# A change to a kernel

A Trainium2 kernel in Tile. Each change is traced through the code before it is run; then its result is given, and at the end why.

## The inputs

From the reference program:

~~~python
D_MODEL = 1024
BATCH = 1
SEQ = 2048
DEPTH = 1
CHUNK = 64
N_META = 16
META_PAD = CHUNK - N_META
GDN_HEADS = 8
GDN_DK = 128
GDN_DV = 128
GDN_CONV = 4
GDN_QK_W = GDN_HEADS * GDN_DK
GDN_V_W = GDN_HEADS * GDN_DV
SWA_HEADS = 16
SWA_KV_HEADS = 4
SWA_GROUPS = SWA_HEADS // SWA_KV_HEADS
SWA_HD = 64
SWA_Q_W = SWA_HEADS * SWA_HD
SWA_KV_W = SWA_KV_HEADS * SWA_HD
WINDOW = 128
WINDOW_CHUNKS = WINDOW // CHUNK
N_BRANCH = 2
IN_WIDTHS = (GDN_QK_W, GDN_QK_W, GDN_V_W, GDN_V_W, GDN_HEADS, GDN_HEADS,
             SWA_Q_W, SWA_KV_W, SWA_KV_W, SWA_Q_W, D_MODEL, D_MODEL)
IN_VALUE_SEGMENTS = (2, 8)
DEEPNORM_ALPHA = (2.0 * DEPTH) ** 0.25
DEEPNORM_BETA = (8.0 * DEPTH) ** -0.25
LN_EPS = 1e-5
RMS_EPS = 1e-6
L2_EPS = 1e-6
kernel_name = "hybrid_gdn_swa_sink_alibi_metatoken_deepnorm"
_drawn_inputs = setup_inputs
def setup_inputs(seed: int = 0) -> dict:
    key = jax.random.key(seed)
    ks = jax.random.split(key, 16)
    f32 = jnp.float32
    x = jax.random.normal(ks[0], (BATCH, SEQ, D_MODEL), f32)
    meta_tokens = jax.random.normal(ks[1], (N_META, D_MODEL), f32)
    seg_keys = jax.random.split(ks[2], len(IN_WIDTHS))
    segs = []
    for i, (sk, wd) in enumerate(zip(seg_keys, IN_WIDTHS)):
        scale = D_MODEL ** -0.5 * (DEEPNORM_BETA if i in IN_VALUE_SEGMENTS else 1.0)
        segs.append(jax.random.normal(sk, (DEPTH, D_MODEL, wd), f32) * scale)
    w_in = jnp.concatenate(segs, axis=2)
    b_gate = 0.01 * jax.random.normal(ks[3], (DEPTH, N_BRANCH * D_MODEL), f32)
    conv_w = jax.random.normal(ks[4], (DEPTH, GDN_CONV, 2 * GDN_QK_W + GDN_V_W), f32) * (GDN_CONV ** -0.5)
    a_log = jnp.log(jax.random.uniform(ks[5], (DEPTH, GDN_HEADS), f32, minval=1.0, maxval=16.0))
    dt = jnp.exp(jax.random.uniform(ks[6], (DEPTH, GDN_HEADS), f32,
                                    minval=math.log(1e-3), maxval=math.log(1e-1)))
    dt_bias = dt + jnp.log(-jnp.expm1(-dt))
    gdn_norm_w = 1.0 + 0.02 * jax.random.normal(ks[7], (DEPTH, GDN_DV), f32)
    sinks = jax.random.normal(ks[8], (DEPTH, SWA_HEADS), f32)
    w_proj_a = jax.random.normal(ks[9], (DEPTH, GDN_V_W, D_MODEL), f32) * (GDN_V_W ** -0.5 * DEEPNORM_BETA)
    w_proj_b = jax.random.normal(ks[10], (DEPTH, SWA_Q_W, D_MODEL), f32) * (SWA_Q_W ** -0.5 * DEEPNORM_BETA)
    w_out = jax.random.normal(ks[11], (DEPTH, D_MODEL, D_MODEL), f32) * (D_MODEL ** -0.5 * DEEPNORM_BETA)
    ln_w = 1.0 + 0.02 * jax.random.normal(ks[12], (DEPTH, D_MODEL), f32)
    ln_b = 0.02 * jax.random.normal(ks[13], (DEPTH, D_MODEL), f32)
    return {"x": x, "meta_tokens": meta_tokens, "w_in": w_in, "b_gate": b_gate,
            "conv_w": conv_w, "a_log": a_log, "dt_bias": dt_bias, "gdn_norm_w": gdn_norm_w,
            "sinks": sinks, "w_proj_a": w_proj_a, "w_proj_b": w_proj_b, "w_out": w_out,
            "ln_w": ln_w, "ln_b": ln_b}
def setup_inputs(seed=0):
    import zlib
    import numpy as np
    out = dict(_drawn_inputs(seed))
    spreads = {}
    factors = {'meta_tokens': 8.0,
     'b_gate': 23.773,
     'a_log': 3.05,
     'gdn_norm_w': 48.491,
     'sinks': 8.0,
     'w_proj_b': 3.788,
     'ln_w': 8.35,
     'ln_b': 7.935}
    for name, (base, spread) in spreads.items():
        noise = np.random.default_rng([zlib.crc32(name.encode()), seed]).standard_normal(out[name].shape)
        drawn = base * np.exp(spread * noise) if base else spread * noise
        out[name] = __import__('jax').numpy.asarray(drawn.astype(out[name].dtype))
    for name, factor in factors.items():
        out[name] = (out[name] * factor).astype(out[name].dtype)
    return out
~~~

## The kernel

This version passes the check below. Parts that the changes do not touch are left out, as marked.

~~~python
import heapq
import math
from contextlib import ExitStack
import numpy as np
import concourse.bass as bass
import concourse.tile as tile
from concourse import mybir
from concourse._compat import with_exitstack
F32 = mybir.dt.float32
F32R = mybir.dt.float32r
BF16 = mybir.dt.bfloat16
I32 = mybir.dt.int32
# ... lines 13 to 15 left out
P = 128
D = 1024
SEQ = 2048
TB = 512
NK = 8
NC4 = TB // P
NM = 16
NH = 8
KV = 4
ALPHA = 2.0 ** 0.25
LN_EPS = 1e-5
# ... lines 27 to 35 left out
def weight_order(nblk):
# ... lines 37 to 41 left out
    for b in range(nblk):
# ... lines 43 to 52 left out
        for kv in range(1, KV):
# ... lines 54 to 62 left out
        r += [("wo", i) for i in range(8)]
    return r, pool
@with_exitstack
def hybrid_kernel(
# ... lines 67 to 70 left out
    xmT: bass.AP,
    wfm: bass.AP,
    wtm: bass.AP,
    wo: bass.AP,
    convw: bass.AP,
    alog: bass.AP,
    dtb: bass.AP,
    gnw: bass.AP,
    sinks: bass.AP,
    bgate: bass.AP,
    lnw: bass.AP,
    lnb: bass.AP,
    cmat: bass.AP,
    xinit: bass.AP,
    xminit: bass.AP,
    swab: bass.AP,
    mdist: bass.AP,
    slope: bass.AP,
    out_: bass.AP,
):
    nc = tc.nc
    ctx.enter_context(tc.manual_schedule())
    V, A, G, T, SY = nc.vector, nc.scalar, nc.gpsimd, nc.tensor, nc.sync
    seq = xtok.shape[0]
    nblk = seq // TB
    cp = ctx.enter_context(tc.tile_pool(name="cp", bufs=1))
    wp = ctx.enter_context(tc.tile_pool(name="wp", bufs=2))
# ... lines 98 to 100 left out
    tp = ctx.enter_context(tc.tile_pool(name="tp", bufs=2))
    pa = ctx.enter_context(tc.tile_pool(name="pa", bufs=4, space=bass.MemoryType.PSUM))
# ... lines 103 to 106 left out
    def nm(s):
        cnt[0] += 1
        return f"{s}_{cnt[0]}"
    def g4(shape, dt=F32):
        return gp.tile(shape, dt, tag="g", name=nm("g"))
    def y4(shape, dt=F32):
        return gp.tile(shape, dt, tag="g", name=nm("y"))
    def s2(shape, dt=F32):
        return sp.tile(shape, dt, tag="s", name=nm("s"))
    def tiny(shape, tag, bufs=None):
        if bufs is None:
            bufs = 1 if tag[0] == "m" and tag not in ("mn", "mv") or tag[:2] == "gm" and tag[-1] not in "eg" else 2
        return tp.tile(shape, F32, tag=tag, name=nm(tag), bufs=bufs)
    def bank(pool=None):
        if pool is None:
            return pp.tile([P, 512], F32, tag="ps", name=nm("ps"))
        return pool.tile([P, 512], F32, tag="acc", name=nm("acc"))
    f = lambda ap: ap.bitcast(F32)
# ... lines 125 to 166 stand in the diff
    kmt = cp.tile([P, 2, KV, NM], F32R, name="kmt")
    xm = cp.tile([P, NK, 32], F32R, name="xm")
    kd = dp.tile([2, 2 * P, seq], F32, name="kd")
    vd = dp.tile([NM + seq, KV, 2, 64], F32, name="vd")
    def rsqrt_small(dst, x, shp, tag):
        hx = tiny(shp, tag + "h")
        it = tp.tile(shp, I32, tag=tag + "i", name=nm(tag + "i"))
        t = tiny(shp, tag + "t")
        V.tensor_scalar(out=it, in0=x.bitcast(I32), scalar1=1, scalar2=None, op0=ALU.logical_shift_right)
        V.tensor_scalar(out=dst.bitcast(I32), in0=it, scalar1=-1.0, scalar2=MAGIC, op0=ALU.mult, op1=ALU.add)
        V.tensor_scalar(out=hx, in0=x, scalar1=-0.5, scalar2=None, op0=ALU.mult)
        for _ in range(3):
            V.tensor_tensor(out=t, in0=dst, in1=dst, op=ALU.mult)
            V.tensor_tensor(out=t, in0=t, in1=hx, op=ALU.mult)
            V.scalar_tensor_tensor(out=dst, in0=t, scalar=1.5, in1=dst, op0=ALU.add, op1=ALU.mult)
    wlist, on_pool = weight_order(nblk)
    raws, parts = {}, {}
    state = {"dma": 0, "split": 0, "use": 0}
    def w_src(key):
        if key[0] == "tm":
            n = 2 if key[1] == 2 else 3
            return wtm[:, 3 * key[1]:3 * key[1] + n, :], [P, n, 272]
        if key[0] == "wo":
            return wo[key[1] // 4, :, 2 * (key[1] % 4):2 * (key[1] % 4) + 2, :], [P, 2, 512]
        return wfm[key[1]], [P, NK, P]
    clock = {"now": 0, "n": 0}
    waiting = []
    def bg(gen, after=0):
        if after:
            clock["n"] += 1
            heapq.heappush(waiting, (clock["now"] + after, clock["n"], gen))
            return
        try:
            r = next(gen)
        except StopIteration:
            return
        if callable(r):
            def poll(r=r):
                while not r():
                    yield 1
                bg(gen)
            bg(poll())
            return
        bg(gen, r)
    def tick():
        clock["now"] += 1
        while waiting and waiting[0][0] <= clock["now"]:
            bg(heapq.heappop(waiting)[2])
# ... lines 215 to 217 left out
    def run(fill, chain=None, rate=0.0):
        due = 0.0
        for g_ in fill:
            for _ in g_:
                tick()
                due += rate
                while due >= 1.0 and chain is not None:
                    if next(chain, True):
                        chain = None
                    due -= 1.0
        for _ in chain or ():
            tick()
    def next_dma():
        i = state["dma"]
        if i < len(wlist) and i < state["use"] + 2:
            src, shape = w_src(wlist[i])
            raw = wp.tile(shape, F32, tag="wr", name=nm("wr"))
            SY.dma_start(out=raw, in_=src)
            raws[i] = (raw, shape)
            state["dma"] += 1
    def next_split():
        i = state["split"]
        if i >= len(wlist) or i >= state["use"] + 1:
# ... lines 241 to 249 stand in the diff
            return
        if i:
            yield LO
        split_lo(lo, raw, hi)
# ... lines 254 to 263 stand in the diff
        return parts.pop(i)
    def proj(u, rh, rl, done, meta=None):
        wh, wl = get_w(("fm", u))
        ps = bank(pa)
        n = 0
        for k in range(NK):
            for w_, r_ in ((wh, rh), (wh, rl), (wl, rh)):
                T.matmul(ps, w_[:, k, :], r_(k), start=(n == 0), stop=(n == 3 * NK - 1))
                n += 1
                if meta is not None and n == 12:
                    pm = bank()
                    for k_ in range(NK):
                        T.matmul(pm[:32, :P], xm[:, k_, :], wh[:, k_, :], start=(k_ == 0), stop=False)
                        T.matmul(pm[:32, :P], xm[:, k_, :], wl[:, k_, :], start=False, stop=(k_ == NK - 1))
                if n % 6 == 0 and n < 3 * NK:
                    yield
        def end():
            if meta is not None:
                ms = s2([32, P])
                A.activation(ms, pm[:32, :P], AF.Copy)
                yield 3
                pf = pm[:, 256:256 + NM]
                T.matmul(pf, ms, i2, start=True, stop=True)
                meta(pf)
            yield from done(ps)
        bg(end())
        yield
    def gates_math(src, n, pr, res):
        shp = [pr, n, NH]
        sg = f"gm{n}"
        be = tiny(shp, sg + "be")
        V.tensor_scalar(out=be, in0=src[:, :, 0:8], scalar1=-80.0, scalar2=None, op0=ALU.max)
        u = tiny(shp, sg + "u")
        V.tensor_tensor(out=u, in0=src[:, :, 8:16], in1=dtt[:pr].unsqueeze(1).to_broadcast(shp), op=ALU.add)
        nu = tiny(shp, sg + "nu")
        V.scalar_tensor_tensor(out=nu, in0=u, scalar=-1.0, in1=u, op0=ALU.mult, op1=ALU.min)
        A.activation(be, be, AF.Exp, scale=-1.0)
        w = tiny(shp, sg + "w")
        A.activation(w, nu, AF.Exp)
        yield 1
        V.tensor_scalar(out=be, in0=be, scalar1=1.0, scalar2=None, op0=ALU.add)
        V.reciprocal(out=be, in_=be)
        t = tiny(shp, sg + "t")
        V.tensor_scalar(out=t, in0=w, scalar1=2.0, scalar2=None, op0=ALU.add)
        V.reciprocal(out=t, in_=t)
        V.tensor_tensor(out=t, in0=t, in1=w, op=ALU.mult)
        z = tiny(shp, sg + "z")
        V.tensor_tensor(out=z, in0=t, in1=t, op=ALU.mult)
        pl = tiny(shp, sg + "pl")
        V.tensor_scalar(out=pl, in0=z, scalar1=2.0 / 17, scalar2=2.0 / 15, op0=ALU.mult, op1=ALU.add)
        for c in (13, 11, 9, 7, 5, 3, 1):
            V.tensor_tensor(out=pl, in0=pl, in1=z, op=ALU.mult)
            V.tensor_scalar(out=pl, in0=pl, scalar1=2.0 / c, scalar2=None, op0=ALU.add)
        V.tensor_tensor(out=pl, in0=pl, in1=t, op=ALU.mult)
        V.scalar_tensor_tensor(out=pl, in0=u, scalar=0.0, in1=pl, op0=ALU.max, op1=ALU.add)
# ... lines 319 to 328 stand in the diff
        V.tensor_copy(ms, psm[:32, :272])
        yield 2
        pf = bank()
        T.matmul(pf[:NM, :272], i2, ms, start=True, stop=True)
        vm = s2([NM, KV, 2, 64], F32R)
        pv = pf[:NM, :256].rearrange("p (k d) -> p k d", k=KV)
        A.activation(vm[:, :, 0, :], pv, AF.Copy)
        V.tensor_tensor(out=vm[:, :, 1, :], in0=pv, in1=f(vm[:, :, 0, :]), op=ALU.subtract)
# ... lines 337 to 339 left out
        SY.dma_start(out=vd[0:NM], in_=f(vm))
        r = {}
        yield from gates_math(bm, 1, NM, r)
        yield 2
        pe = bank()
        T.matmul(pe[:NM, :NH], strict[:NM, :NM], r["g"][:, 0, :], start=True, stop=True)
        es = cp.tile([NM, NH], F32, name="esm")
        A.activation(es, pe[:NM, :NH], AF.Exp)
        bk = cp.tile([NM, 2, NH], F32, name="bgm")
# ... lines 349 to 351 left out
    def meta_kb(u):
        def go(pf):
            for i in range(2):
                kv = 2 * u + i
                src = pf[64 * i:64 * i + 64, :NM]
                A.activation(kmt[0:64, 0, kv, :], src, AF.Copy)
                A.activation(kmt[64:128, 0, kv, :], src, AF.Copy)
                V.tensor_tensor(out=kmt[0:64, 1, kv, :], in0=src, in1=f(kmt[64 * i:64 * i + 64, 0, kv, :]), op=ALU.subtract)
        return go
    def meta_conv(g, mstage, kind):
        base = (U_KA, U_VA)[kind] + 2 * g
        acc = tiny([P, 2, NM], "macc")
        tmp = tiny([P, 2, NM], "mtmp")
        for tap in range(4):
            wv = cw[:, base:base + 2, tap].unsqueeze(2).to_broadcast([P, 2, NM])
            V.tensor_tensor(out=tmp if tap else acc, in0=mstage[:, 2 * kind:2 * kind + 2, tap:tap + NM], in1=wv, op=ALU.mult)
            if tap:
                V.tensor_tensor(out=acc, in0=acc, in1=tmp, op=ALU.add)
        yield 1
        th = tiny([P, 2, NM], "mth")
        A.activation(th, acc, AF.Tanh, scale=0.5)
        yield 1
        km = tiny([P, 2, NM], "mkm")
        V.scalar_tensor_tensor(out=km, in0=th, scalar=1.0, in1=acc, op0=ALU.add, op1=ALU.mult)
        yield 2
        pt = bank()
        for i in range(2):
            T.transpose(out=pt[:NM, i * P:i * P + P], in_=km[:, i, :], identity=ident)
        kt = g4([NM, 2, P])
        A.activation(kt, pt[:NM, 0:256].rearrange("p (h d) -> p h d", h=2), AF.Copy)
        return km, kt
    def meta_heads(g, mstage, ok):
        h0 = 2 * g
        yield lambda: ok("kT", 1) and "es" in meta
        km, kt = yield from meta_conv(g, mstage, 0)
        pk = bank()
# ... lines 388 to 390 left out
        G.tensor_tensor(
            out=gt,
            in0=tri[:NM, :NM].unsqueeze(1).to_broadcast([NM, 2, NM]),
            in1=meta["g"][:, h0:h0 + 2].unsqueeze(2).to_broadcast([NM, 2, NM]),
# ... lines 395 to 400 left out
        pe = bank()
        T.matmul(pe[:NM, :32], strict[:NM, :NM], gt, start=True, stop=False)
        T.matmul(pe[:NM, :32], identb[:NM, :NM], maskb[:NM, :NM].unsqueeze(1).to_broadcast([NM, 2, NM]), start=False, stop=True)
        E = tiny([NM, 32], "mE")
        A.activation(E, pe[:NM, :32], AF.Exp)
        yield 2
        V.tensor_scalar(out=ss, in0=ss, scalar1=4e-6, scalar2=None, op0=ALU.add)
        rk = tiny([NM, 2], "mrk")
        rsqrt_small(rk, ss, [NM, 2], "mrs")
        irk = tiny([NM, 2], "mirk")
        V.tensor_tensor(out=irk, in0=ss, in1=rk, op=ALU.mult)
        cj = tiny([NM, 2], "mcj")
        V.reciprocal(out=cj, in_=ss)
        V.tensor_tensor(out=cj, in0=cj, in1=meta["b"][:, h0:h0 + 2], op=ALU.mult)
        ncj = tiny([NM, 2], "mncj")
        V.tensor_scalar(out=ncj, in0=cj, scalar1=-1.0, scalar2=None, op0=ALU.mult)
        ce = tiny([NM, 2], "mce")
        V.tensor_tensor(out=ce, in0=cj, in1=meta["es"][:, h0:h0 + 2], op=ALU.mult)
# ... lines 419 to 423 left out
        d1 = dq.tile([2, NM, NM], F32, tag="md1", name=nm("md1"))
        SY.dma_start(out=d1.rearrange("s j i -> j s i"), in_=LT)
        yield 2
        lx = g4([2, 3, NM, NM])
        L, X, tm = lx[:, 0], lx[:, 1], lx[:, 2]
        SY.dma_start(out=L, in_=d1)
        SY.dma_start(out=X, in_=xminit)
        yield 3
        for j in range(NM - 1):
            n, r = j + 1, NM - 1 - j
            V.tensor_tensor(out=tm[:, :n, :r], in0=X[:, :n, j:j + 1].to_broadcast([2, n, r]),
                            in1=L[:, j:j + 1, j + 1:].to_broadcast([2, n, r]), op=ALU.mult)
            V.tensor_tensor(out=X[:, :n, j + 1:], in0=X[:, :n, j + 1:], in1=tm[:, :n, :r], op=ALU.add)
# ... lines 437 to 439 left out
        d2 = dq.tile([2, NM, NM], F32, tag="md2", name=nm("md2"))
        SY.dma_start(out=d2, in_=X)
        yield 2
        XT = tiny([NM, 2, NM], "mXT")
        SY.dma_start(out=XT, in_=d2.rearrange("s j i -> j s i"))
        yield lambda: ok("vT", 1)
        _, vt = yield from meta_conv(g, mstage, 1)
        yield 1
        R = s2([NM, 2, P])
# ... lines 449 to 451 left out
        pw = bank()
        for hh in range(2):
            T.matmul(pw[:NM, hh * P:hh * P + P], XT[:, hh, :], R[:, hh, :], start=True, stop=True)
        wc = s2([NM, 2, P])
# ... lines 456 to 458 left out
        pS = bank()
# ... lines 460 to 463 left out
    def load_x(b, q, dst, lag):
        xh, xl = dst
        raw = y4([P, 2, TB])
        SY.dma_start(out=raw, in_=xT[:, 2 * q:2 * q + 2, b * TB:(b + 1) * TB])
        if lag:
            yield lag
        h = xp.tile([P, 2, TB], F32R, tag="x", name=nm("xh"))
        A.activation(h, raw, AF.Copy)
        if lag:
            yield 2
        l = xp.tile([P, 2, TB], F32R, tag="x", name=nm("xl"))
        split_lo(l, raw, h)
        xh.append(h)
        xl.append(l)
    nextx = ([], [])
# ... lines 479 to 484 stand in the diff
        xh, xl = nextx
        fxh = lambda k: xh[k // 2][:, k % 2, :]
        fxl = lambda k: xl[k // 2][:, k % 2, :]
        gates = {}
        def tokens():
            accs = [bank(pa) for _ in range(3)] + [bank()]
            psm = bank() if first else None
            for kq in range(3):
                wh, wl = get_w(("tm", kq))
                for k4 in range(min(3, NK - 3 * kq)):
                    k = 3 * kq + k4
                    st, en = k == 0, k == NK - 1
                    for c in range(NC4):
                        xa = fxh(k)[:, c * P:(c + 1) * P]
                        xb = fxl(k)[:, c * P:(c + 1) * P]
                        T.matmul(accs[c][:, :272], xa, wh[:, k4, :], start=st, stop=False)
                        T.matmul(accs[c][:, :272], xa, wl[:, k4, :], start=False, stop=False)
                        T.matmul(accs[c][:, :272], xb, wh[:, k4, :], start=False, stop=en)
                    if first:
                        T.matmul(psm[:32, :272], xm[:, k, :], wh[:, k4, :], start=st, stop=False)
                        T.matmul(psm[:32, :272], xm[:, k, :], wl[:, k4, :], start=False, stop=en)
                    if k < NK - 1:
                        yield
            def end():
                ba = tiny([P, NC4, 16], "ba")
                for c in range(NC4):
                    V.tensor_copy(ba[:, c, :], accs[c][:, 256:272])
                bg(gates_math(ba, NC4, P, gates))
                vs = []
                for c in range(NC4):
                    vst = s2([P, KV, 2, 64], F32R)
                    pv = accs[c][:, :256].rearrange("p (k d) -> p k d", k=KV)
                    A.activation(vst[:, :, 0, :], pv, AF.Copy)
                    vs.append((vst, pv))
                yield 1
                for c, (vst, pv) in enumerate(vs):
                    V.tensor_tensor(out=vst[:, :, 1, :], in0=pv, in1=f(vst[:, :, 0, :]), op=ALU.subtract)
                yield 2
                for c, (vst, pv) in enumerate(vs):
                    SY.dma_start(out=vd[NM + t0 + c * P:NM + t0 + (c + 1) * P], in_=f(vst))
            bg(end())
            if first:
                bg(meta_tok(psm))
            yield
        def decays():
            yield from until(lambda: "g" in gates)
            gdec = gates["g"]
            pe = bank()
            for i, m in enumerate((tri, strict, ones)):
                T.matmul(pe[:, i * 32:i * 32 + 32], m, gdec.rearrange("p c h -> p (c h)"), start=True, stop=True)
            eg = tiny([P, 3, NC4, NH], "eg")
            A.activation(eg, pe[:, :96].rearrange("p (t c h) -> p t c h", c=NC4, t=3), AF.Exp)
            yield
            neg = tiny([P, NC4, NH], "neg")
            V.tensor_scalar(out=neg, in0=eg[:, 0], scalar1=-1.0, scalar2=None, op0=ALU.mult)
            gates["eg"], gates["neg"] = eg, neg
        def k_b(u):
            def done(ps):
                kh = s2([P, TB], F32R)
                A.activation(kh, ps, AF.Copy)
                yield 1
                kl = s2([P, TB], F32R)
                V.tensor_tensor(out=kl, in0=ps, in1=f(kh), op=ALU.subtract)
                yield 1
                SY.dma_start(out=kd[0, u * P:(u + 1) * P, t0:t0 + TB], in_=f(kh))
                SY.dma_start(out=kd[1, u * P:(u + 1) * P, t0:t0 + TB], in_=f(kl))
            return proj(U_KB + u, fxh, fxl, done, meta_kb(u) if first else None)
        gr = [dict() for _ in range(4)]
        sr = [dict() for _ in range(KV)]
        def lazy(d, key, i, dt=F32):
            def get():
                if key not in d:
                    d[key] = g4([P, 2, TB], dt)
# ... lines 558 to 560 left out
        def conv_unit(s, dst, mdst):
            def mgo(pf):
                if mdst is not None:
                    A.activation(mdst, pf[:, :NM], AF.Copy)
                A.activation(carry[:, s, :], pf[:, NM - 3:NM], AF.Copy)
            def done(ps):
                st = tp.tile([P, TB + 4], F32, tag="st", name=nm("st"))
                A.activation(st[:, 3:TB + 3], ps, AF.Copy)
                acc = s2([P, TB])
                A.activation(acc, ps, AF.Copy, scale=cw[:, s, 3:4])
# ... lines 571 to 721 left out
        def stage_c(g):
# ... lines 723 to 816 left out
            def end():
                yield lambda: ("so", NC4 - 1) in d
                V.scalar_tensor_tensor(out=so, in0=so, scalar=1.0 / P, in1=sq, op0=ALU.mult, op1=ALU.add)
                ro = tiny([P, 2, NC4], "ro")
                rsqrt_small(ro, so, [P, 2, NC4], "rs")
                for hh in range(2):
                    for c in range(NC4):
                        V.tensor_scalar(out=o[:, hh, c, :], in0=o[:, hh, c, :], scalar1=ro[:, hh, c:c + 1], scalar2=None, op0=ALU.mult)
                d["o"] = o
            bg(end(), 1)
        def stage_y(g):
# ... lines 828 to 836 left out
            def end():
                yield 1
                yh = y4([P, 2, TB], F32R)
                A.activation(yh, zs, AF.Copy)
                yield 2
                yl = y4([P, 2, TB], F32R)
                split_lo(yl, zs, yh)
                ya.append((yh, yl))
# ... lines 845 to 861 left out
        def swa_load(kv, cp2):
            d = sr[kv]
            if cp2 == 0:
                d["bias"] = g4([P, 2, 2, 208])
                SY.dma_start(out=d["bias"], in_=swab[kv])
            n0 = 8 * b + 2 * cp2
            KX = g4([P, 2, 2, 208], F32R)
            VX = s2([P, 2, 2, 2 * 64], F32R)
            starts = []
            for ch in range(2):
                n = n0 + ch
                s = max(0, 2 - n) * 64
                starts.append(s)
                ka = (n - 2) * 64 + s
                kn = 192 - s
                r0 = 64 * kv
                SY.dma_start(out=f(KX[0:64, :, ch, s:192]), in_=kd[:, r0:r0 + 64, ka:ka + kn].rearrange("l d t -> d l t"))
                SY.dma_start(out=f(KX[64:128, 0, ch, s:192]), in_=kd[0, r0:r0 + 64, ka:ka + kn])
                kt = (208 - s) // 2
                SY.dma_start(out=f(VX[0:kt, ch, 0, :]), in_=vd[NM + ka:NM + ka + kt, kv].rearrange("t l d -> t (l d)"))
                SY.dma_start(out=f(VX[0:kn - kt, ch, 1, :]), in_=vd[NM + ka + kt:NM + ka + kn, kv].rearrange("t l d -> t (l d)"))
                SY.dma_start(out=f(VX[kn - kt:kt, ch, 1, :]), in_=vd[0:NM, kv].rearrange("t l d -> t (l d)"))
            G.tensor_copy(KX[:, 0, :, 192:208], f(kmt[:, 0, kv, :]).unsqueeze(1).to_broadcast([P, 2, NM]))
            G.tensor_copy(KX[0:64, 1, :, 192:208], f(kmt[0:64, 1, kv, :]).unsqueeze(1).to_broadcast([64, 2, NM]))
            mo = tiny([P, 2, NM], "mo", 3)
            for ch in range(2):
                G.tensor_scalar(out=mo[:, ch, :], in0=md, scalar1=float(64 * (n0 + ch)), scalar2=None, op0=ALU.add)
            return KX, VX, starts, mo
        def swa_bias(kv, mo):
            for ch in range(2):
                G.tensor_tensor(
                    out=sr[kv]["bias"][:, ch, :, 192:208], in0=mo[:, ch:ch + 1, :].to_broadcast([P, 2, NM]),
                    in1=slp[:, 2 * kv:2 * kv + 2].unsqueeze(2).to_broadcast([P, 2, NM]), op=ALU.mult)
        def swa_front(kv, cp2, KX, VX, starts, mo):
            d = sr[kv]
            bias = d["bias"]
            Pt = g4([P, 2, 2, 208])
# ... lines 899 to 902 left out
            for ch in range(2):
                s = starts[ch]
                pS = bank()
# ... lines 906 to 909 left out
                for rt in range(2):
                    V.tensor_tensor_reduce(out=Pt[:, ch, rt, s:208], in0=pS[:, rt * 256 + s:rt * 256 + 208], in1=bias[:, ch, rt, s:208],
                                           scale=1.0, scalar=nsnk[:, 2 * kv + rt:2 * kv + rt + 1], op0=ALU.add, op1=ALU.min,
                                           accum_out=mn[:, ch, rt:rt + 1])
            V.tensor_tensor(out=m2, in0=mn, in1=snk[:, 2 * kv:2 * kv + 2].unsqueeze(1).to_broadcast([P, 2, 2]), op=ALU.add)
            def end():
                yield 1
                for ch in range(2):
                    s = starts[ch]
                    for rt in range(2):
                        A.activation(Pt[:, ch, rt, s:208], Pt[:, ch, rt, s:208], AF.Exp, scale=-1.0, bias=mn[:, ch, rt:rt + 1],
                                     accum_out=ls[:, ch, rt:rt + 1])
                A.activation(m2, m2, AF.Exp)
                yield 2
                V.tensor_tensor(out=ls, in0=ls, in1=m2, op=ALU.add)
                V.reciprocal(out=ls, in_=ls)
                for ch in range(2):
                    s = starts[ch]
                    for rt in range(2):
                        V.tensor_scalar(out=Pt[:, ch, rt, s:208], in0=Pt[:, ch, rt, s:208], scalar1=ls[:, ch, rt:rt + 1], scalar2=None, op0=ALU.mult)
                w["n"] = 1
            bg(end())
            return w
        def swa_turn(ch, w):
# ... lines 934 to 936 left out
            pT = bank()
            for j in range(2):
                for rt in range(2):
                    T.transpose(out=pT[0:kt, j * 256 + rt * P:j * 256 + rt * P + P], in_=Pt[:, ch, rt, s + j * kt:s + j * kt + kt], identity=ident)
            ph = s2([P, 512], F32R)
            A.activation(ph[0:kt], pT[0:kt], AF.Copy)
            def end():
                yield 1
                pl = s2([P, 512], F32R)
                V.tensor_tensor(out=pl[0:kt], in0=pT[0:kt], in1=f(ph[0:kt]), op=ALU.subtract)
                w["p", ch] = kt, ph, pl
            bg(end())
# ... lines 949 to 956 left out
        def swa_out(kv, cp2, w):
            zs, pO = sr[kv]["zs"], w["pO"]
            os_ = s2([64, 512])
            A.activation(os_, pO[64:128], AF.Copy)
            V.tensor_tensor(out=os_, in0=pO[0:64], in1=os_, op=ALU.add)
            for hf in range(2):
                sl = slice(64 * hf, 64 * hf + 64)
                tt = slice(cp2 * P, cp2 * P + P)
                V.tensor_tensor(out=zs[sl, :, tt], in0=os_[:, hf * 256:hf * 256 + 256].rearrange("p (h t) -> p h t", h=2), in1=zs[sl, :, tt], op=ALU.mult)
            if cp2 < 3:
                return
            def end():
                yield 1
                yh = y4([P, 2, TB], F32R)
                A.activation(yh, zs, AF.Copy)
                yield 2
                yl = y4([P, 2, TB], F32R)
                split_lo(yl, zs, yh)
# ... lines 975 to 983 stand in the diff
            yield
            late = None
            for i, (kv, cp2) in enumerate(seqn):
                w = nxt
                if i + 2 < len(seqn):
                    ld.append(swa_load(*seqn[i + 2]))
                if i + 1 < len(seqn):
                    k2 = seqn[i + 1][0]
                    yield from until(lambda: ("q", 1) in sr[k2])
                    swa_bias(k2, ld[0][3])
                    nxt = swa_front(*seqn[i + 1], *ld.pop(0))
                    yield
                yield from until(lambda: w["n"])
# ... lines 997 to 1003 left out
                yield from until(lambda: ("p", 0) in w and ("ok", "zs", 1) in sr[kv])
                w["pO"] = bank()
# ... lines 1006 to 1010 left out
            yield from until(lambda: ("p", 1) in w)
            late()
            yield
        ya, yb, mix = [], [], []
# ... lines 1015 to 1017 left out
        def gate_unit(u, br):
            def done(ps):
                if br == 0:
                    gt_[u] = g4([P, 2, TB])
                A.activation(gt_[u][:, br, :], ps, AF.Tanh, scale=0.5, bias=bg_[:, 8 * br + u:8 * br + u + 1])
# ... lines 1023 to 1025 left out
        def branch_unit(u, br):
            def done(ps):
                t = gt_[u]
                V.scalar_tensor_tensor(out=t[:, br, :], in0=t[:, br, :], scalar=1.0, in1=ps, op0=ALU.add, op1=ALU.mult)
# ... lines 1030 to 1032 left out
                if u % 2 == 0:
                    gt_["m"] = g4([P, 2, TB])
                m = gt_["m"]
                G.tensor_tensor(out=m[:, u % 2, :], in0=t[:, 0, :], in1=t[:, 1, :], op=ALU.add)
# ... lines 1037 to 1041 left out
                A.activation(mh, m, AF.Copy)
# ... lines 1043 to 1045 left out
                mix.append((mh, ml))
            def go():
                y = ya if br == 0 else yb
                yield from until(lambda: len(y) == KV)
                fy = fb if br else fa
                yield from proj((U_PB if br else U_PA) + u, fy(0), fy(1), done)
            return go()
        def project(nx):
            xr = []
            for c in range(NC4):
                r = y4([P, D])
# ... lines 1057 to 1088 stand in the diff
                    if half == 0 and not last:
# ... lines 1090 to 1117 stand in the diff
            y = [stage_y(g - 1)] if g else []
            z = z_units(g)
            if g < 3:
                u = stage_a(g + 1)
                if y:
                    fill = u[:2] + y + [stage_b1(g + 1)] + u[2:] + z + [stage_b2(g + 1)]
                else:
# ... lines 1125 to 1131 stand in the diff
        run(u[:1] + [stage_y(3)] + u[1:], swa(), RATES[4])
        for v in range(8):
            if v >= NG:
                run([gate_unit(v, 0), gate_unit(v, 1)])
            run([branch_unit(v, 0), branch_unit(v, 1)])
        nextx = ([], [])
        run([project(nextx)])
        return nextx
    for b in range(nblk):
# ... lines 1141 to 1143 left out
def _layout(inp):
# ... lines 1145 to 1147 left out
    seq = x.shape[0]
    w = a["w_in"][0]
    o = {}
    o["xT"] = x.T.reshape(NK, P, seq).transpose(1, 0, 2)
    o["xtok"] = x
    o["xmT"] = a["meta_tokens"].T.reshape(NK, P, NM).transpose(1, 0, 2)
    offs = np.cumsum([0, 1024, 1024, 1024, 1024, 8, 8, 1024, 256, 256, 1024, 1024, 1024])
    seg = [w[:, offs[i]:offs[i + 1]] for i in range(12)]
    hp = np.array([[4 * kv + p, 4 * kv + 2 + p] for kv in range(KV) for p in range(2)]).reshape(-1)
# ... lines 1157 to 1160 left out
    nu = fm.shape[1] // P
    o["wfm"] = fm.reshape(NK, P, nu, P).transpose(2, 1, 0, 3)
    tm = np.concatenate([seg[8], seg[4], seg[5]], axis=1)
    o["wtm"] = tm.reshape(NK, P, 272).transpose(1, 0, 2)
    o["wo"] = a["w_out"][0].reshape(NK, P, 2, 512).transpose(2, 1, 0, 3)
    o["convw"] = a["conv_w"][0].reshape(4, 24, P).transpose(2, 1, 0)
    o["alog"] = a["a_log"]
    o["dtb"] = a["dt_bias"]
    o["gnw"] = a["gdn_norm_w"].reshape(P, 1)
    sk = a["sinks"][0].reshape(8, 2)
    o["sinks"] = np.concatenate([np.broadcast_to(sk[None, :, i], (64, 8)) for i in range(2)], axis=0)
    o["bgate"] = a["b_gate"][0].reshape(16, P).T
# ... lines 1173 to 1175 left out
    cm = np.zeros((P, 4, P), f32)
    cm[:, 0] = np.eye(P)
    cm[:, 1] = r[:, None] <= r[None, :]
    cm[:, 2] = r[:, None] > r[None, :]
    cm[:, 3] = np.where(r[None, :] < r[:, None], -1e30, 0.0)
    o["cmat"] = cm
    xi = np.zeros((P, 8, 32), f32)
    for p in range(P):
        for m in range(8):
            xi[p, m, 4 * m + p // 32] = 1.0
    o["xinit"] = xi
# ... lines 1187 to 1190 left out
    sb = np.zeros((KV, P, 2, 2, 208), f32)
    sl = np.zeros((P, 8), f32)
    for kv in range(KV):
        for rt in range(2):
            for e in range(2):
                s = slopes[4 * kv + 2 * rt + e]
                sb[kv, 64 * e:64 * e + 64, :, rt, :192] = (s * dist)[:, None, :]
                sl[64 * e:64 * e + 64, 2 * kv + rt] = s
    o["swab"] = sb
    o["mdist"] = (np.tile(i, 2)[:, None] + 16 - np.arange(16)[None, :]).astype(f32)
    o["slope"] = sl
    return {k: np.ascontiguousarray(v) for k, v in o.items()}
_NAMES = ["xT", "xtok", "xmT", "wfm", "wtm", "wo", "convw", "alog", "dtb", "gnw", "sinks", "bgate", "lnw", "lnb",
          "cmat", "xinit", "xminit", "swab", "mdist", "slope"]
def kernel(**inputs):
    import concourse.bacc as _bacc
    import concourse.tile as _tile
    from concourse.bass_utils import run_bass_kernel_spmd as _run
# ... lines 1209 to 1211 left out
    for name in _NAMES:
        arr = lay[name]
        arrays[f"in_{name}_dram"] = arr
        args.append(nc.dram_tensor(f"in_{name}_dram", arr.shape, mybir.dt.from_np(arr.dtype), kind="ExternalInput").ap())
    seq = lay["xtok"].shape[0]
# ... lines 1217 to 1221 left out
~~~

## The check

Each version is built for the chip and then run in the instruction-level simulator with its race detector on. The run must end, and the outputs must be finite and agree with the reference within bounds. A version can fail by a data race, a semaphore race, a deadlock, NaN or inf, wrong values, a read of memory that it has not written, or a refusal by the build. The simulator fills memory that was never written with NaN and refuses most reads of bytes that still belong to an earlier tile. Tile gives a tile its slot at its first write; tiles of one tag take their slots in the order in which the code first writes them, while other ready work may be reordered; a deadlock over slots is found when the kernel is built. The race detector takes semaphore waits and drains, with what follows from them, as order. Queue order serves between TensorE's matmuls and transposes, except in the row-tile case below; on another engine it does not order a compute instruction's write after an earlier compute instruction's read, whatever the distance. It also counts as data races, when nothing orders them, two engines on one PSUM bank and 32-partition quadrant, reads included; two matmuls from different row tiles of one tiling mode into one bank and quadrant; and two Pool instructions in which different Q7 cores both read or both write the same 16 partitions, the cores being counted from each operand's start partition. A wait on an engine's compute instruction covers its earlier compute instructions. Most reads of SBUF or PSUM bytes last written under another tensor's name are refused, padding included.

## Change 1, to the kernel above

~~~diff
--- before.py
+++ after.py
@@ -125,42 +125,6 @@
     def split_lo(out_, src, hi, pool=False):
         eng = G if pool else V
         eng.tensor_tensor(out=out_, in0=src, in1=f(hi), op=ALU.subtract)
-    cm = cp.tile([P, 4, P], F32, name="cm")
-    SY.dma_start(out=cm, in_=cmat)
-    ident = cm[:, 0, :]
-    tri = cm[:, 1, :]
-    strict = cm[:, 2, :]
-    ones = cp.tile([P, P], F32, name="ones")
-    V.memset(ones, 1.0)
-    identb = cp.tile([P, P], BF16, name="identb")
-    V.tensor_copy(identb, ident)
-    maskb = cp.tile([P, P], BF16, name="maskb")
-    V.tensor_copy(maskb, cm[:, 3, :])
-    i2 = cp.tile([32, NM], F32, name="i2")
-    V.tensor_tensor(out=i2, in0=cm[0:32, 0, 0:16], in1=cm[0:32, 0, 16:32], op=ALU.add)
-    cw = cp.tile([P, 24, 4], F32, name="cw")
-    SY.dma_start(out=cw, in_=convw)
-    expa = cp.tile([P, NH], F32, name="expa")
-    SY.dma_start(out=expa, in_=alog.to_broadcast([P, NH]))
-    A.activation(expa, expa, AF.Exp)
-    V.tensor_scalar(out=expa, in0=expa, scalar1=-1.0, scalar2=None, op0=ALU.mult)
-    dtt = cp.tile([P, NH], F32, name="dtt")
-    SY.dma_start(out=dtt, in_=dtb.to_broadcast([P, NH]))
-    gw = cp.tile([P, 1], F32, name="gw")
-    SY.dma_start(out=gw, in_=gnw)
-    snk = cp.tile([P, 8], F32, name="snk")
-    SY.dma_start(out=snk, in_=sinks)
-    nsnk = cp.tile([P, 8], F32, name="nsnk")
-    V.tensor_scalar(out=nsnk, in0=snk, scalar1=-1.0, scalar2=None, op0=ALU.mult)
-    bg_ = cp.tile([P, 16], F32, name="bg_")
-    SY.dma_start(out=bg_, in_=bgate)
-    V.tensor_scalar(out=bg_, in0=bg_, scalar1=0.5, scalar2=None, op0=ALU.mult)
-    xi = cp.tile([P, 8, 32], F32, name="xi")
-    SY.dma_start(out=xi, in_=xinit)
-    md = cp.tile([P, NM], F32, name="md")
-    SY.dma_start(out=md, in_=mdist)
-    slp = cp.tile([P, 8], F32, name="slp")
-    SY.dma_start(out=slp, in_=slope)
     S = [cp.tile([P, 2, P], F32, name=f"S{g}") for g in range(4)]
     carry = cp.tile([P, 24, 3], F32, name="carry")
     junk = cp.tile([P, P], F32, name="junk")
@@ -241,9 +205,10 @@
             return
         state["split"] += 1
         raw, shape = raws.pop(i)
-        hi = wp.tile(shape, F32R, tag="wh", name=nm("wh"))
+        keep = i >= len(wlist) - 4
+        hi = g4(shape, F32R) if keep else wp.tile(shape, F32R, tag="wh", name=nm("wh"))
         A.activation(hi, raw, AF.Copy)
-        lo = wp.tile(shape, F32R, tag="wl", name=nm("wl"))
+        lo = g4(shape, F32R) if keep else wp.tile(shape, F32R, tag="wl", name=nm("wl"))
         parts[i] = (hi, lo)
         if i in on_pool:
             split_lo(lo, raw, hi, True)
@@ -254,10 +219,6 @@
     def get_w(key):
         i = state["use"]
         assert wlist[i] == key, (wlist[i], key)
-        if i == 0:
-            for _ in range(2):
-                next_dma()
-            bg(next_split())
         state["use"] += 1
         next_dma()
         bg(next_split())
@@ -319,10 +280,6 @@
         gg = tiny(shp, sg + "g")
         V.tensor_tensor(out=gg, in0=pl, in1=expa[:pr].unsqueeze(1).to_broadcast(shp), op=ALU.mult)
         res["b"], res["g"] = be, gg
-    xmr = s2([P, NK, NM])
-    SY.dma_start(out=xmr, in_=xmT)
-    A.activation(xm[:, :, 0:NM], xmr, AF.Copy)
-    V.tensor_tensor(out=xm[:, :, NM:32], in0=xmr, in1=f(xm[:, :, 0:NM]), op=ALU.subtract)
     meta = {}
     def meta_tok(psm):
         ms = s2([32, 272])
@@ -479,6 +436,51 @@
     for q in range(4):
         for _ in load_x(0, q, nextx, 0):
             pass
+        if q < 2:
+            next_dma()
+        if q == 0:
+            for _ in next_split():
+                pass
+    xmr = s2([P, NK, NM])
+    SY.dma_start(out=xmr, in_=xmT)
+    A.activation(xm[:, :, 0:NM], xmr, AF.Copy)
+    V.tensor_tensor(out=xm[:, :, NM:32], in0=xmr, in1=f(xm[:, :, 0:NM]), op=ALU.subtract)
+    cm = cp.tile([P, 4, P], F32, name="cm")
+    SY.dma_start(out=cm, in_=cmat)
+    ident = cm[:, 0, :]
+    tri = cm[:, 1, :]
+    strict = cm[:, 2, :]
+    ones = cp.tile([P, P], F32, name="ones")
+    V.memset(ones, 1.0)
+    identb = cp.tile([P, P], BF16, name="identb")
+    V.tensor_copy(identb, ident)
+    maskb = cp.tile([P, P], BF16, name="maskb")
+    V.tensor_copy(maskb, cm[:, 3, :])
+    i2 = cp.tile([32, NM], F32, name="i2")
+    V.tensor_tensor(out=i2, in0=cm[0:32, 0, 0:16], in1=cm[0:32, 0, 16:32], op=ALU.add)
+    cw = cp.tile([P, 24, 4], F32, name="cw")
+    SY.dma_start(out=cw, in_=convw)
+    expa = cp.tile([P, NH], F32, name="expa")
+    SY.dma_start(out=expa, in_=alog.to_broadcast([P, NH]))
+    A.activation(expa, expa, AF.Exp)
+    V.tensor_scalar(out=expa, in0=expa, scalar1=-1.0, scalar2=None, op0=ALU.mult)
+    dtt = cp.tile([P, NH], F32, name="dtt")
+    SY.dma_start(out=dtt, in_=dtb.to_broadcast([P, NH]))
+    gw = cp.tile([P, 1], F32, name="gw")
+    SY.dma_start(out=gw, in_=gnw)
+    snk = cp.tile([P, 8], F32, name="snk")
+    SY.dma_start(out=snk, in_=sinks)
+    nsnk = cp.tile([P, 8], F32, name="nsnk")
+    V.tensor_scalar(out=nsnk, in0=snk, scalar1=-1.0, scalar2=None, op0=ALU.mult)
+    bg_ = cp.tile([P, 16], F32, name="bg_")
+    SY.dma_start(out=bg_, in_=bgate)
+    V.tensor_scalar(out=bg_, in0=bg_, scalar1=0.5, scalar2=None, op0=ALU.mult)
+    xi = cp.tile([P, 8, 32], F32, name="xi")
+    SY.dma_start(out=xi, in_=xinit)
+    md = cp.tile([P, NM], F32, name="md")
+    SY.dma_start(out=md, in_=mdist)
+    slp = cp.tile([P, 8], F32, name="slp")
+    SY.dma_start(out=slp, in_=slope)
     def block(b, nextx):
         t0 = b * TB
         first, last = b == 0, b == nblk - 1
@@ -975,9 +977,13 @@
                 yb.append((yh, yl))
             sr[kv] = None
             bg(end())
+        seqn = [(kv, c) for kv in range(KV) for c in range(4)]
+        ld = []
+        def swa_first():
+            ld.extend(swa_load(*seqn[i]) for i in range(2))
+            return
+            yield
         def swa():
-            seqn = [(kv, c) for kv in range(KV) for c in range(4)]
-            ld = [swa_load(*seqn[i]) for i in range(2)]
             yield from until(lambda: ("q", 1) in sr[0])
             swa_bias(0, ld[0][3])
             nxt = swa_front(*seqn[0], *ld.pop(0))
@@ -1057,32 +1063,53 @@
                 SY.dma_start(out=r, in_=xtok[t0 + c * P:t0 + (c + 1) * P, :])
                 xr.append(r)
             bss = [tiny([P, 2, 6], "bs", 5) for c in range(NC4)]
-            def norm():
+            def norm_params():
                 lw = y4([P, D])
                 SY.dma_start(out=lw, in_=lnw.to_broadcast([P, D]))
                 lb = y4([P, D])
                 SY.dma_start(out=lb, in_=lnb.to_broadcast([P, D]))
+                return lw, lb
+            def scale(n, mv):
+                var = tiny([P, n], "var")
+                V.tensor_scalar(out=var, in0=mv[:, :, 1], scalar1=16.0 * LN_EPS, scalar2=None, op0=ALU.add)
+                rs = tiny([P, n], "lrs")
+                rsqrt_small(rs, var, [P, n], "ln")
+                nmr = tiny([P, n], "nmr")
+                V.scalar_tensor_tensor(out=nmr, in0=mv[:, :, 0], scalar=-1.0, in1=rs, op0=ALU.mult, op1=ALU.mult)
+                return rs, nmr
+            def norm():
+                lw, lb = norm_params()
                 mv = tiny([P, NC4, 2], "mv")
                 for c in range(NC4):
                     V.bn_aggr(out=mv[:, c, :], in_=bss[c])
-                var = tiny([P, NC4], "var")
-                V.tensor_scalar(out=var, in0=mv[:, :, 1], scalar1=16.0 * LN_EPS, scalar2=None, op0=ALU.add)
-                rs = tiny([P, NC4], "lrs")
-                rsqrt_small(rs, var, [P, NC4], "ln")
-                nmr = tiny([P, NC4], "nmr")
-                V.scalar_tensor_tensor(out=nmr, in0=mv[:, :, 0], scalar=-1.0, in1=rs, op0=ALU.mult, op1=ALU.mult)
-                for c in range(NC4):
-                    if not last:
-                        yield 2
+                rs, nmr = scale(NC4, mv)
+                for c in range(NC4):
+                    yield 2
                     A.activation(xr[c], xr[c], AF.Identity, scale=rs[:, c:c + 1], bias=nmr[:, c:c + 1])
-                    if not last:
-                        yield 1
+                    yield 1
                     V.tensor_tensor(out=xr[c], in0=xr[c], in1=lw, op=ALU.mult)
                     G.tensor_tensor(out=xr[c], in0=xr[c], in1=lb, op=ALU.add)
-                    if not last:
-                        yield 3
+                    yield 3
                     SY.dma_start(out=out_[t0 + c * P:t0 + (c + 1) * P, :], in_=xr[c])
-            for half in range(2):
+            def norm_row(c, params):
+                lw, lb = params
+                mv = tiny([P, 1, 2], "mvr")
+                V.bn_aggr(out=mv[:, 0, :], in_=bss[c])
+                rs, nmr = scale(1, mv)
+                for h in range(2):
+                    sl = slice(512 * h, 512 * h + 512)
+                    A.activation(xr[c][:, sl], xr[c][:, sl], AF.Identity, scale=rs, bias=nmr)
+                for h in range(2):
+                    sl = slice(512 * h, 512 * h + 512)
+                    V.tensor_tensor(out=xr[c][:, sl], in0=xr[c][:, sl], in1=lw[:, sl], op=ALU.mult)
+                    (V if c == NC4 - 1 else G).tensor_tensor(out=xr[c][:, sl], in0=xr[c][:, sl], in1=lb[:, sl], op=ALU.add)
+                    SY.dma_start(out=out_[t0 + c * P:t0 + (c + 1) * P, sl], in_=xr[c][:, sl])
+            def sums(c, half, acc):
+                sl = slice(half * 512, half * 512 + 512)
+                V.scalar_tensor_tensor(out=xr[c][:, sl], in0=xr[c][:, sl], scalar=4.0 * ALPHA, in1=acc, op0=ALU.mult, op1=ALU.add)
+            def stats(c, half):
+                V.bn_stats(out=bss[c][:, half, :], in_=xr[c][:, half * 512:half * 512 + 512])
+            def half_by_parts(half):
                 accs = [bank(pa) if half == 0 else bank() for _ in range(NC4)]
                 for kq in range(4):
                     wh, wl = get_w(("wo", 4 * half + kq))
@@ -1090,28 +1117,46 @@
                         bg(load_x(b + 1, kq, nx, 4))
                     yield from until(lambda: len(mix) > kq)
                     for k2 in range(2):
-                        st = kq == 0 and k2 == 0
-                        en = kq == 3 and k2 == 1
                         for c in range(NC4):
-                            ah = mix[kq][0][:, k2, c * P:(c + 1) * P]
-                            al = mix[kq][1][:, k2, c * P:(c + 1) * P]
-                            T.matmul(accs[c], ah, wh[:, k2, :], start=st, stop=False)
-                            T.matmul(accs[c], ah, wl[:, k2, :], start=False, stop=False)
-                            T.matmul(accs[c], al, wh[:, k2, :], start=False, stop=en)
-                            if c % 2 == 1 and not en:
+                            terms(accs[c], c, kq, k2, wh, wl)
+                            if c % 2 == 1 and (kq, k2) != (3, 1):
                                 yield
-                def end(half=half, accs=accs):
+                def end():
                     for c in range(NC4):
-                        sl = slice(half * 512, half * 512 + 512)
-                        V.scalar_tensor_tensor(out=xr[c][:, sl], in0=xr[c][:, sl], scalar=4.0 * ALPHA, in1=accs[c], op0=ALU.mult, op1=ALU.add)
+                        sums(c, half, accs[c])
                     for c in range(NC4):
-                        if half == 0 or not last:
-                            yield 2
-                        V.bn_stats(out=bss[c][:, half, :], in_=xr[c][:, half * 512:half * 512 + 512])
+                        yield 2
+                        stats(c, half)
                     if half == 1:
                         yield from norm()
                 bg(end())
                 yield
+            def half_by_rows():
+                ws = [get_w(("wo", 4 + kq)) for kq in range(4)]
+                params = norm_params()
+                for c in range(NC4):
+                    acc = bank()
+                    for kq in range(4):
+                        for k2 in range(2):
+                            terms(acc, c, kq, k2, *ws[kq])
+                        if kq < 3:
+                            yield
+                    def end(c=c, acc=acc):
+                        sums(c, 1, acc)
+                        stats(c, 1)
+                        norm_row(c, params)
+                        return
+                        yield
+                    bg(end())
+                    yield
+            def terms(acc, c, kq, k2, wh, wl):
+                ah = mix[kq][0][:, k2, c * P:(c + 1) * P]
+                al = mix[kq][1][:, k2, c * P:(c + 1) * P]
+                T.matmul(acc, ah, wh[:, k2, :], start=kq == 0 and k2 == 0, stop=False)
+                T.matmul(acc, ah, wl[:, k2, :], start=False, stop=False)
+                T.matmul(acc, al, wh[:, k2, :], start=False, stop=kq == 3 and k2 == 1)
+            yield from half_by_parts(0)
+            yield from half_by_rows() if last else half_by_parts(1)
         u = stage_a(0)
         run([tokens(), u[0], decays(), u[1], u[2], stage_b1(0), u[3], u[4], u[5], k_b(0), k_b(1), stage_b2(0)])
         for g in range(4):
@@ -1125,7 +1170,7 @@
                     fill = u[:2] + z[:1] + [stage_b1(g + 1)] + u[2:] + z[1:] + [stage_b2(g + 1)]
             else:
                 u = swa_proj(0)
-                fill = u[:1] + y + u[1:] + z
+                fill = u[:1] + y + u[1:] + z[:1] + [swa_first()] + z[1:]
             run(fill, stage_c(g), RATES[g])
         u = [p_ for kv in range(1, KV) for p_ in swa_proj(kv)]
         u += [gate_unit(v, br) for v in range(NG) for br in range(2)]
~~~

### Trace

1. The diff, hunk by hunk.
 - Constant loads (`cm`, `ones`, `identb`, `maskb`, `i2`, `cw`, `expa`, `dtt`, `gw`, `snk`, `nsnk`, `bg_`, `xi`, `md`, `slp`) leave the head and return after the `load_x` loop; pool `cp`.
 - `next_split`: the last four weights take `hi` and `lo` from tag `g` instead of `wh`/`wl`; shape [P, 2, 512].
 - `get_w`: the `i == 0` start is removed; two `next_dma()` and one `next_split()` move into the `load_x` loop.
 - `xmr` and the writes of `xm` move behind that loop; `xmr` has tag `s`.
 - `swa_first` issues the first two `swa_load` during `stage_c(3)`; tags `g`, `s`, `mo`, `bias`.
 - `project`: `norm_params`, `scale`, `norm_row`, `sums`, `stats`, `half_by_parts`, `half_by_rows`, `terms`; the last block's second half runs by rows, one `ps` bank each; new tag `mvr`.

2. Moved constants. Does anything read them before they are written? `load_x` uses `y4`, `xp`, `split_lo` and `xT` only. `gates_math`, `meta_heads` and the rest are function bodies, called from `run` inside `block`, after the new position. The names are assigned before any call. Closed by `def block(b, nextx)` standing after them.

3. Start of the weights. With `use = 0`, `next_dma` admits `i < 2`: q=0 loads weight 0, q=1 loads weight 1. `next_split` admits `i < 1` and pops `raws[0]`, present since `next_dma` comes first. `if i: yield LO` is skipped for i=0, so `lo` is written at once. The first `get_w` sets `use = 1`, loads weight 2 and splits weight 1, as before. Closed.

4. `swa_first`. `ld.extend(...)` runs on the first `next`, with no yield, so `run` executes it whole. It reads `kd` and `vd`, whose writers `k_b(0)`, `k_b(1)` and `tokens` are in the first `run` of the block. `mo` has 3 slots: two in `ld` plus one in use, as before. `VX` holds two `s` slots through `z[1:]` and the rest of `stage_c(3)`. The size of `sp` and the stage's demand are left out, so no total is formed.

5. Which weights are kept? `weight_order` ends each block with `("wo", 0..7)`, so `i >= len(wlist) - 4` means wo4 to wo7 of the last block. Let a be the index of wo4. The slot size [2, 512] fp32 is 4 KiB, equal to `y4([P, 2, TB])`. wo4 is split in `get_w(("wo", 3))`. Between that and `half_by_rows` there are three yields in kq=3 plus the one after `bg(end())`: four ticks.

6. `half_by_rows`: `ws = [get_w(("wo", 4 + kq)) for kq in range(4)]`. No tick falls between the four calls. By hand, starting from `use = a`, with raws a and a+1 loaded and a split:
 - `get_w(wo4)`: `use = a+1`; `next_dma` loads raw6 (a+2 < a+3) into raw4's slot, whose two reads are past. `next_split` takes wo5: `A.activation(hi5, raw5)`, then `yield LO`. lo5 is pending.
 - `get_w(wo5)`: `use = a+2`; `next_dma` issues the load of raw7. Tag `wr` lies in `wp`, `bufs=2`, and the two live tiles are raw5 and raw6. Then hi6 is written from raw6; lo6 is pending.
 - `get_w(wo6)`: `next_dma` has nothing left; hi7 is written from raw7; lo7 is pending.
 - `get_w(wo7)`: nothing to load or split.
 The pops find their entries, because `parts[i] = (hi, lo)` is set before the yield.

7. Does raw7 get a slot? raw5's last reader is `split_lo(lo, raw, hi)` of wo5, in code after the load of raw7. The load on SY must wait for that VectorE instruction. Alone that is harmless if VectorE can go ahead: it needs raw5 and hi5, both earlier. The further condition is the slot of lo5 itself.

8. Slots of lo5. It is now a `g` tile, by `g4(shape, F32R) if keep`. First writes of tag `g` in code order: hi5, hi6, hi7, then `lw` and `lb` from `norm_params()`, and only after the first `yield` of row 0 (one tick at the soonest) lo5. Tiles of one tag are first written in code order. So lo5's first write comes after hi7's. hi7 is read from raw7; raw7's load needs raw5's slot; raw5 is released only after the split into lo5. The ring is: lo5 after hi7, hi7 after raw7, raw7 after raw5's release, release after lo5. A free `g` slot does not open it, because the ring is over order. Three `wr` slots would be needed, and `bufs=2` gives two.

9. Was this ring present before? `hi` had tag `wh` and `lo` tag `wl`, so a late `lo` never stood behind a later `hi` in one tag. Also several ticks lay between `get_w` calls (four in the `half` loop), in which the pending `lo` was issued before the next raw load. Both protections go in the same change.

10. Could the split be immediate? `if i in on_pool` writes `lo` at once through Pool and returns, which would remove the ring for wo5. The body that fills `pool` is left out. The printed end is `r += [("wo", i) for i in range(8)]` followed at once by `return r, pool`, with no addition of these last indices after them. It cannot be proved that an earlier line does not name them.

11. Reads of `wl` in row 0. kq=0 uses wo4's, written. After one tick kq=1 uses lo5. If `LO` is 1, the tick issues lo5, lo6 and lo7 in time. If `LO` is 2 or more, the matmul stands in the code before the write of its operand. `LO` is left out; earlier uses permit up to 3. This is a second, conditional fault, one that would be met as an unwritten read.

12. Other places in `project`. Half 0's `stats(c, 0)` come 2, 4, 6 and 8 ticks after its `bg(end())`; rows finish at 4, 8, 12 and 16, so each `bn_aggr` has both halves. `norm_row` writes `xr[c]` after `stats(c, 0)` has read it. `mvr` has one slot and only VectorE users, read in `scale` before the next row. Each `acc` is one 2 KiB bank of 512 fp32, with `start` only at kq=0, k2=0 and one group per bank, which fits the Trainium skill's PSUM rules on accumulation groups. Pool touches only SBUF. `scale=rs` and `bias=nmr` are [P, 1].

13. Weighing. The ring of step 8 arises for any positive `LO` if wo5 is not a Pool split, and it is found when the kernel is built, before simulation. The unwritten read of step 11 needs a larger `LO`. The `s` demand of step 4 is only possible. The forecast is a slot deadlock over `wr` and `g` in the last block's `half_by_rows`, with the unseen `on_pool` set as the main uncertainty.

Verdict before the run: it deadlocks (chance of passing: 24 in 100).

### Result

The version deadlocked.

~~~text
DeadlockException: Deadlock detected!
Tile wr_4678_27716 (needed by I-27717, InstDMACopy from kernel.py::199) is waiting for a slot of tag 'wr' of pool 'wp' (bufs=2); all of that tag's slots are held by wr_4672_27677, wr_4675_27711.
If the tiles on a line above must be live at the same time, raise bufs= for their tag or give some of them another tag.
  line 1263, in kernel: with _tile.TileContext(nc) as tc:
~~~

## Trying a fix

Step 8 found it: `wr_4672`, `wr_4675` and `wr_4678` are raw5, raw6 and raw7, the last loaded by I-27717 at line 199, with `bufs=2`. A repair must write each kept `lo` before the next `get_w`; skipping `yield LO` for `keep` does so.

~~~diff
--- before.py
+++ after.py
@@ -214,5 +214,5 @@
             split_lo(lo, raw, hi, True)
             return
-        if i:
+        if i and not keep:
             yield LO
         split_lo(lo, raw, hi)
~~~

Tag `g` is now written hi5, lo5, hi6, lo6, hi7, lo7, `lw`, `lb`. The split of wo5 precedes raw7's load, so raw5 is released, and row 0 reads only written parts, whatever `LO` is. The risk is `g` space: eight kept tiles, four `xr`, `lw` and `lb`, and likely eight of `mix` make 22. The eight `ya` and eight `yb` tiles have been read by then, so that probably fits. Chance of passing: 85 in 100.

The patched version passed the check.

The run confirms that the early `lo` writes open the ring and that the slots suffice; the version was not run on a chip. The patch cures the fault for the check and gives up the `LO` delay of the kept splits. "A repair must write each kept `lo` before the next `get_w`" is too strong for the ring alone: a third `wr` slot, or separate tags for hi and lo with slots for all four tiles in each, would by the same reasoning also open it, but the read of step 11 would still depend on `LO`; neither was run. The place of `mix` was guessed.

## Why change 1 failed

The rule, stated for Tile, is that tiles of one tag are first written in the order in which the code writes them. A load that waits for a release must therefore not feed a first write that stands, in the order of its tag, before the write on which that release depends. Here raw7's load feeds hi7, which stands before lo5 in tag `g`. Before the change, the separate tags `wh` and `wl` and the ticks between the `get_w` calls protected these lines.

On a chip. The build stops while the instructions are being ordered, so no program exists and nothing reaches a chip.

The trace in hindsight. Steps 7 and 8 decided it. Step 5 is false: "three yields in kq=3" and "four ticks". The guard `(kq, k2) != (3, 1)` leaves two yields, so three ticks with the final one; the ring is unaffected. Step 1 lists `bias` among the tags of `swa_first`, but there is no such tag: `d["bias"] = g4([P, 2, 2, 208])` is a tile of tag `g`. This does not touch the ring either. Step 10 rested on the left-out filling of `on_pool`. The runs settle it: the patched line stands after the Pool branch has returned, so it could open the ring only if wo5 is not split on Pool. Step 11 rested on the left-out `LO` and was not run; in the patched version each kept `lo` is written within `next_split`, so that hazard is gone for any `LO`. Its "earlier uses permit up to 3" is not borne out by the printed lines: `tokens` yields only twice after `get_w(("tm", 2))` before `u[0]` follows, so the bound is 2 unless the next weight is split on Pool or left-out lines add ticks. Step 4's doubt about tag `s` closes for this check, since `swa_first` stays in the patched version.

To carry over. When several prefetching calls are placed back to back and their deferred writes move into a tag shared with the immediate ones, list that tag's first writes in code order and check that no load feeding one of them waits for a buffer which is released only after a write further down the list.
